# A change to a kernel

A Trainium2 kernel in Tile. Each change is traced through the code before it is run; then its result is given, and at the end why.

## The inputs

From the reference program:

~~~python
D_MODEL = 1024
BATCH = 1
SEQ = 512
DEPTH = 2
N_A_LAYERS = max(1, DEPTH // 2)
N_B_LAYERS = DEPTH - N_A_LAYERS
SSM_GROUP = 16
SSM_GROUPS = D_MODEL // SSM_GROUP
SSM_STATE = 64
STEP_MIN = 1e-3
STEP_MAX = 1e-1
N_HEADS = 16
QK_NOPE_DIM = 64
QK_ROPE_DIM = 32
QK_DIM = QK_NOPE_DIM + QK_ROPE_DIM
V_DIM = 64
Q_LORA_RANK = 384
KV_LORA_RANK = 256
ROPE_THETA = 10000.0
Q_BLOCK = 128
D_FF = -(-8 * D_MODEL // (3 * 256)) * 256
EPS = 1e-6
NEG_INF = -1e30
kernel_name = 'yoco_s5_mla_hybrid'
~~~

The reference program's inputs, by name, type and shape:

~~~text
x: float32 [1, 512, 1024]
positions: int32 [1, 512]
mix_norm: float32 [2, 1024]
ffn_norm: float32 [2, 1024]
ffn_w_gate_up: float32 [2, 1024, 5632]
ffn_w_down: float32 [2, 2816, 1024]
ssm_w_in: float32 [1, 1024, 1024]
ssm_lambda_re: float32 [1, 64, 64]
ssm_lambda_im: float32 [1, 64, 64]
ssm_log_step: float32 [1, 64]
ssm_b_re: float32 [1, 64, 64, 16]
ssm_b_im: float32 [1, 64, 64, 16]
ssm_c_re: float32 [1, 64, 16, 64]
ssm_c_im: float32 [1, 64, 16, 64]
ssm_d: float32 [1, 1024]
ssm_w_glu: float32 [1, 1024, 2048]
kv_in_norm: float32 [1024]
mla_w_kv_a: float32 [1024, 288]
mla_kv_a_norm: float32 [256]
mla_w_kv_b: float32 [256, 2048]
mla_k_nope_norm: float32 [64]
mla_k_rope_norm: float32 [32]
mla_w_q_a: float32 [1, 1024, 384]
mla_q_a_norm: float32 [1, 384]
mla_w_q_b: float32 [1, 384, 1536]
mla_q_nope_norm: float32 [1, 64]
mla_q_rope_norm: float32 [1, 32]
mla_w_o: float32 [1, 1024, 1024]
~~~

## The kernel

This version passes the check below. Parts that the changes do not touch are left out, as marked.

~~~python
from contextlib import ExitStack
import numpy as np
import concourse.bass as bass
from concourse import mybir
F32 = mybir.dt.float32
F32R = mybir.dt.float32r
BF16 = mybir.dt.bfloat16
I32 = mybir.dt.int32
AF = mybir.ActivationFunctionType
ALU = mybir.AluOpType
AX = mybir.AxisListType
PSUM = bass.MemoryType.PSUM
P = 128
D = 1024
S = 512
KD = D // P
DFF = 2816
KF = DFF // P
T = 4
C = S // T
NPAIR = 32
NCT = 8
PPC = NPAIR // NCT
# ... lines 24 to 27 left out
MAGIC = 12582912.0
LOG2E = 1.4426950408889634
PI = float(np.float32(np.pi))
def _round12(v):
    m, e = np.frexp(np.float64(v))
    return float(np.ldexp(np.round(m * 4096.0) / 4096.0, e))
INV1 = _round12(1.0 / (2.0 * np.pi))
INV2 = _round12(1.0 / (2.0 * np.pi) - INV1)
INV3 = float(np.float32(1.0 / (2.0 * np.pi) - INV1 - INV2))
LN2H = _round12(np.log(2.0))
LN2L = float(np.float32(np.log(2.0) - LN2H))
TWO_PI_DOWN = float(np.nextafter(np.float32(2.0 * np.pi), np.float32(0.0)))
TWO_PI_SAFE = TWO_PI_DOWN * (1.0 - 2.0 ** -22)
def const_table():
# ... lines 42 to 48 stand in the diff
    inv = np.float32(10000.0) ** (-np.arange(0, 32, 2, dtype=np.float32) / np.float32(32))
    cols["invfreq"] = np.broadcast_to(inv, (P, 16))
    cols["ones"] = np.ones((P, P))
    off, at, parts = {}, 0, []
    for n, a in cols.items():
        off[n] = (at, at + a.shape[1])
        at += a.shape[1]
        parts.append(np.asarray(a, np.float32))
    return np.concatenate(parts, axis=1), off
_CONST, _COFF = const_table()
TCARGS = {"schedule_with_timeline_sim": True}
class Trunk:
    def __init__(self, ctx, tc, a):
        self.ctx, self.tc, self.nc, self.a = ctx, tc, tc.nc, a
        nc = self.nc
        self.const = ctx.enter_context(tc.tile_pool(name="const", bufs=1))
        self.psp = ctx.enter_context(tc.tile_pool(name="psp", bufs=1, space=PSUM))
        self.wp = ctx.enter_context(tc.tile_pool(name="wp", bufs=1))
        self.ct = self.const.tile([P, _CONST.shape[1]], F32, name="ctab")
        self.sm = self.const.tile([P, a["smalls"].shape[1]], F32, name="smalls")
        self.x = self.const.tile([P, KD, S], F32, name="x")
        self.hp = ctx.enter_context(tc.tile_pool(name="hp", bufs=1))
        self.eps = self.const.tile([P, 1], F32, name="eps")
        nc.vector.memset(self.eps, EPS)
        self.halfpi = self.const.tile([P, 1], F32, name="halfpi")
        nc.vector.memset(self.halfpi, float(np.pi / 2))
    def c(self, n):
        lo, hi = _COFF[n]
        return self.ct[:, lo:hi]
# ... lines 78 to 81 left out
        at = 0
# ... lines 83 to 86 left out
    def ps(self, tag="ps"):
        i = self.nb[tag].pop(0)
        self.nb[tag].append(i)
        return self.psp.tile([P, 512], F32, name="ps_" + tag, tag=f"bank{i}")
    def weights(self, src, shape, gain=None, pieces=1):
        nc = self.nc
        cols = int(np.prod(shape))
        w = self.wp.tile([P, 1024], F32, name="w", bufs=2)[:, :cols]
        wh = self.wp.tile([P, 1024], F32R, name="wh", bufs=3)[:, :cols]
        wl = self.wp.tile([P, 1024], F32R, name="wl", bufs=3)[:, :cols]
        for i in range(pieces):
            c = slice(i * cols // pieces, (i + 1) * cols // pieces)
            nc.sync.dma_start(out=w[:, c], in_=src[:, c])
        if gain is not None:
            m = cols // gain.shape[1]
            wv = w.rearrange("p (k m) -> p k m", m=m)
            nc.gpsimd.tensor_tensor(out=wv, in0=wv, in1=gain.unsqueeze(2).broadcast_to([P, gain.shape[1], m]), op=ALU.mult)
        for i in range(pieces):
            c = slice(i * cols // pieces, (i + 1) * cols // pieces)
            nc.scalar.activation(out=wh[:, c], in_=w[:, c], func=AF.Copy)
# ... lines 107 to 119 left out
    def products(self, outs, ws, hs, split=False):
        n = len(hs)
        for ks in ((range(n - 1), range(n - 1, n)) if split else (range(n),)):
# ... lines 123 to 125 left out
    def split(self, hi, lo, src, gain=None):
        nc = self.nc
        if gain is None:
            nc.scalar.activation(out=hi, in_=src, func=AF.Copy)
            nc.vector.tensor_tensor(out=lo, in0=src, in1=hi.bitcast(F32), op=ALU.subtract)
        else:
            nc.scalar.activation(out=hi, in_=src, func=AF.Copy, scale=gain)
            nc.vector.scalar_tensor_tensor(out=lo, in0=src, scalar=gain, in1=hi.bitcast(F32), op0=ALU.mult, op1=ALU.subtract)
    def rsqrt(self, pool, out, src, scale, tag):
# ... lines 135 to 139 left out
        v.tensor_scalar(out=x, in0=src, scalar1=scale, scalar2=EPS, op0=ALU.mult, op1=ALU.add)
# ... lines 141 to 146 left out
    def round_off(self, out, src, scale=1.0):
        v = self.nc.vector
        v.tensor_scalar(out=out, in0=src, scalar1=scale, scalar2=MAGIC, op0=ALU.mult, op1=ALU.add)
        v.tensor_scalar(out=out, in0=out, scalar1=-MAGIC, scalar2=None, op0=ALU.add)
    def exp_exact(self, pool, out, src, tag):
# ... lines 152 to 158 left out
        v.tensor_scalar(out=x, in0=src, scalar1=-87.0, scalar2=88.0, op0=ALU.max, op1=ALU.min)
        self.round_off(n, x, LOG2E)
# ... lines 161 to 168 left out
    def turns(self, pool, x, tag):
# ... lines 170 to 180 left out
        self.round_off(n, f)
# ... lines 182 to 187 left out
        self.round_off(n, p)
        v.tensor_tensor(out=p, in0=f, in1=n, op=ALU.subtract)
        v.tensor_tensor(out=p, in0=p, in1=s, op=ALU.add)
        return f, s, p
    def sincos(self, sin, cos, turns):
        nc = self.nc
        nc.scalar.activation(out=sin, in_=turns, func=AF.Sin, scale=TWO_PI_SAFE)
        nc.scalar.activation(out=turns, in_=turns, func=AF.Abs)
        nc.scalar.activation(out=cos, in_=turns, func=AF.Sin, scale=-TWO_PI_SAFE, bias=self.halfpi)
    def load(self):
        nc, a = self.nc, self.a
# ... lines 199 to 208 stand in the diff
        nc.scalar.activation(out=sq, in_=self.x[:, k, :] if src is None else src, func=AF.Square)
        nc.gpsimd.tensor_tensor(out=acc, in0=acc, in1=sq, op=ALU.add)
        return acc
    def normed(self, gain, name):
        hs, acc = [], None
        for k in range(KD):
            h = self.pair(k, name)
            self.split(h[0], h[1], self.x[:, k], None if gain is None else self.s(gain)[:, k:k + 1])
            acc = self.sumsq(k, acc=acc)
            hs.append(h)
        return hs, acc
    def s5(self):
        tc, nc, a = self.tc, self.nc, self.a
        with ExitStack() as st:
            self.banks(g=4, x=4)
            with ExitStack() as inner:
                zs, gps = self.s5_core(inner)
            for m in range(KD):
                if m >= 2:
                    gps = []
                    for gsel in range(2):
                        w = self.weights(a["w_glu"][2 * m + gsel], (KD, P))
                        ps = self.ps("x")
                        for k in range(KD):
                            self.mm3(ps, (w[0][:, k], w[1][:, k]), zs[k], k == 0, k == KD - 1)
                        gps.append(ps)
                val, gate = gps[2 * m:2 * m + 2] if m < 2 else gps
                sg = self.hp.tile([P, S], F32, name="sg", tag="sq", bufs=2)
# ... lines 237 to 239 left out
    def s5_core(self, st):
        tc, nc, a = self.tc, self.nc, self.a
        v, g = nc.vector, nc.gpsimd
        sp = st.enter_context(tc.tile_pool(name="s5s", bufs=1))
# ... lines 244 to 250 left out
        w_in[1] = [self.weights(a["w_in"][2 + hf], (4, 256)) for hf in range(2)]
        bcs_ = {}
        def load_bc(t):
            bcs_[t] = sp.tile([P, 4, 2 * PPC, 16], F32, name="bc", bufs=3)
# ... lines 255 to 257 left out
        for k in range(KD):
            h = [z.rearrange("p (i c) -> p i c", i=T) for z in self.pair(k, "s")]
            self.split(h[0], h[1], self.x[:, k].rearrange("p (c i) -> p i c", i=T), self.s("mix0")[:, k:k + 1])
            hs.append(h)
        cp = st.enter_context(tc.tile_pool(name="s5c", bufs=2))
        sqs = []
        for k in range(KD):
            if k % 2 == 0:
                two = cp.tile([P, 2, S], F32, name="xsq", tag=("z", "z", "pc", "qc")[k // 2], bufs=2 if k < 4 else 1)
            sqs.append(two[:, k % 2])
            nc.scalar.activation(out=sqs[k], in_=self.x[:, k], func=AF.Square)
        def t32(n, *more):
            return sp.tile([P, NPAIR, *more], F32, name=n)
        def tt(out, x, y, op, eng=v):
            eng.tensor_tensor(out=out, in0=x, in1=y, op=op)
        M_, A_, S_ = ALU.mult, ALU.add, ALU.subtract
        lr, li = self.s("lam_re"), self.s("lam_im")
        step = t32("step")
        self.exp_exact(sp, step, self.s("log_step"), "e")
        th, ls, dr = t32("th"), sp.tile([P, 2, NPAIR], F32, name="ls"), sp.tile([P, 2, NPAIR], F32, name="dr")
        tt(th, li, step, M_)
        tt(ls[:, 0], lr, step, M_)
        v.tensor_scalar(out=ls[:, 1], in0=ls[:, 0], scalar1=float(T), scalar2=None, op0=M_)
        self.exp_exact(sp, dr.rearrange("p a b -> p (a b)"), ls.rearrange("p a b -> p (a b)"), "d")
        decay, rho = dr[:, 0], dr[:, 1]
        f1, s1, ph = self.turns(sp, th, "t")
        F4, n1 = t32("F4"), t32("n1")
        v.tensor_scalar(out=F4, in0=f1, scalar1=float(T), scalar2=None, op0=M_)
        self.round_off(n1, F4)
        tt(F4, F4, n1, S_)
# ... lines 288 to 301 stand in the diff
        g.memset(Ai[:, :, 0:1], 0.0)
        tt(Ar[:, :, 1], decay, cs, M_)
        tt(Ai[:, :, 1], decay, sn, M_)
        mm = cp.tile([P, 4, NPAIR, T], F32, name="mm", tag="Y", bufs=1)
        mm = [mm[:, j] for j in range(4)]
        def cmul(orr, oi, ar, ai, br, bi):
            n = orr.shape[2]
            q = [m[:, :, 0:n] for m in mm]
            tt(q[0], ar, br, M_)
            tt(q[1], ai, bi, M_)
            tt(q[2], ar, bi, M_, g)
            tt(q[3], ai, br, M_, g)
            tt(orr, q[0], q[1], S_)
            tt(oi, q[2], q[3], A_, g)
        def bT(x, n):
            return x.broadcast_to([P, NPAIR, n])
        cmul(Ar[:, :, 2:3], Ai[:, :, 2:3], Ar[:, :, 1:2], Ai[:, :, 1:2], Ar[:, :, 1:2], Ai[:, :, 1:2])
        cmul(Ar[:, :, 3:5], Ai[:, :, 3:5], bT(Ar[:, :, 2:3], 2), bT(Ai[:, :, 2:3], 2), Ar[:, :, 1:3], Ai[:, :, 1:3])
        den, am, fr, fi = t32("den"), t32("am"), t32("fr", 1), t32("fi", 1)
        m1, m2 = t32("n2"), t32("n3")
        tt(m1, lr, lr, M_, g)
        tt(m2, li, li, M_, g)
        tt(den, m1, m2, A_, g)
        v.reciprocal(out=den, in_=den)
        v.tensor_scalar(out=am, in0=Ar[:, :, 1], scalar1=-1.0, scalar2=None, op0=A_)
        for f, x, y, op in ((fr, am, Ai[:, :, 1], A_), (fi, Ai[:, :, 1], am, S_)):
            tt(m1, x, lr, M_)
            tt(m2, y, li, M_)
            tt(m1, m1, m2, op)
            tt(f[:, :, 0], m1, den, M_)
        cmul(Gr, Gi, bT(fr, T), bT(fi, T), Ar[:, :, 0:T], Ai[:, :, 0:T])
        ArS, AiN, GrS, GiS = (sp.tile([P, NCT * 2, 2, 2 * n], F32, name=m) for m, n in (("ArS", T + 1), ("AiN", T + 1), ("GrS", T), ("GiS", T)))
        for o, x, n, signs in ((ArS, Ar, T + 1, (1.0, -1.0)), (AiN, Ai, T + 1, (-1.0, -1.0)), (GrS, Gr, T, (1.0, 1.0)), (GiS, Gi, T, (-1.0, 1.0))):
            for c in range(2):
                nc.scalar.activation(out=o[:, :, c], in_=x.rearrange("p (a e) j -> p a (e j)", e=2), func=AF.Copy, scale=signs[c])
        DI = sp.tile([P, 2 * NCT, 32], F32, name="DI")
        tt(DI, self.s("dskip").unsqueeze(2).broadcast_to([P, 2 * NCT, 32]),
# ... lines 339 to 355 stand in the diff
                w_in[q] = [self.weights(a["w_in"][2 * q + hf], (4, 256)) for hf in range(2)]
            if i2 == 0:
                Us[q] = cp.tile([P, 4 * PPC, T, 16], F32, name="U")
            ups = self.ps(tag)
            for j in range(2):
                for k in range(KD):
                    w = w_in[q][k // 4]
                    i = 2 * i2 + j
                    self.mm3(ups[:, j * 256:(j + 1) * 256], (hs[k][0][:, i, :], hs[k][1][:, i, :]),
                             (w[0][:, k % 4, :], w[1][:, k % 4, :]), k == 0, k == KD - 1)
            halves[half] = ups
        def evacuate(half):
            q, i2 = divmod(half, 2)
            ups = halves.pop(half)
            for j in range(2):
                i = 2 * i2 + j
                nc.scalar.activation(out=Us[q][:, :, T - 1 - i, :], in_=ups[:, j * 256:(j + 1) * 256].rearrange("p (a k) -> p a k", k=16),
                                     func=AF.Copy, scale=rs[:, i:i + 1])
        def coefs(t):
            bc = bcs_.pop(t)
            if t + 3 < NCT:
                load_bc(t + 3)
            def weigh(o, j, n, re, im):
                def bb(x):
                    return x.unsqueeze(2).broadcast_to([P, 2 * PPC, n, 16])
                def gg(x):
                    return x[:, 2 * t:2 * t + 2].rearrange("p a c (e j) -> p (a c e) j", e=2).unsqueeze(3).broadcast_to([P, 2 * PPC, n, 16])
# ... lines 383 to 426 stand in the diff
                    for c in range(2):
                        for e in range(2):
                            for g2 in range(2):
                                h = slice(64 * g2, 64 * g2 + 64)
                                r = 4 * q + 2 * c + e
# ... lines 432 to 438 stand in the diff
                nc.tensor.matmul(out=kps[g2][:, 0:128].rearrange("p (a u k) -> p a u k", a=2, u=T)[:, :, 0:2, :], lhsT=self.c("places")[h],
                                 rhs=DI[h, 2 * t:2 * t + 2].rearrange("p a (u k) -> p a u k", u=2), start=False, stop=True, skip_group_check=True)
            for g2 in range(2):
                k4 = kps[g2][:, 0:128].rearrange("p (a u k) -> p a u k", a=2, u=T)
                for e in range(2):
# ... lines 444 to 450 stand in the diff
            for r in range(4):
                nc.tensor.transpose(out=ps_w[:, r * P:(r + 1) * P], in_=W[:, r], identity=ident)
            WT = cp.tile([P, 2, 2, P], F32, name="WT")
            nc.scalar.activation(out=WT.rearrange("p a b c -> p (a b c)"), in_=ps_w, func=AF.Copy)
            coef[t]["WT"] = WT
        def turn_u(t):
            uT = cp.tile([P, 2, 2, C], F32, name="uT")
            ps_u = self.ps("x")
            U = Us[t // 2].rearrange("p (a e) i k -> p a (e i k)", e=2)
            for r in range(4):
                nc.tensor.transpose(out=ps_u[:, r * C:(r + 1) * C], in_=U[:, 4 * (t % 2) + r], identity=ident)
            nc.scalar.activation(out=uT.rearrange("p a b c -> p (a b c)"), in_=ps_u, func=AF.Copy)
# ... lines 463 to 469 stand in the diff
            for q in range(2):
                for c in range(2):
                    for g2 in range(2):
                        for e in range(2):
                            h = slice(64 * e, 64 * e + 64)
                            nc.tensor.matmul(out=ps_v[e][64 * g2:64 * g2 + 64, (2 * q + c) * C:(2 * q + c + 1) * C],
                                             lhsT=WT[h, q, c, 64 * g2:64 * g2 + 64], rhs=uT[h, q, g2], start=True, stop=True)
            pc, qc = (cp.tile([P, 2, PPC, C], F32, name=n, bufs=1) for n in ("pc", "qc"))
            for e in range(2):
                vv = ps_v[e].rearrange("p (a c k) -> p c a k", a=2, c=2)
                for o, w in ((pc, Cs), (qc, Sn)):
                    tt(o[:, :, 2 * e:2 * e + 2], vv, w[:, 2 * e:2 * e + 2].unsqueeze(1).broadcast_to([P, 2, 2, C]), M_)
            z = cp.tile([P, 2, PPC, C], F32, name="z")
            tt(z[:, 0], pc[:, 0], qc[:, 1], A_)
            tt(z[:, 1], pc[:, 1], qc[:, 0], S_)
            for c in range(2):
                v.tensor_tensor_scan(out=z[:, c].rearrange("p a b -> p (a b)"), data0=RH[b].rearrange("p a b -> p (a b)"),
                                     data1=z[:, c].rearrange("p a b -> p (a b)"), initial=0.0, op0=M_, op1=A_)
            n = C - 1
            xc, xs = (cp.tile([P, 2, PPC, C], F32, name="x" + m, tag=m, bufs=1) for m in ("pc", "qc"))
            for o, w in ((xc, Cs), (xs, Sn)):
                tt(o[:, :, :, :n], z[:, :, :, :n], w[:, :, :n].unsqueeze(1).broadcast_to([P, 2, PPC, n]), M_)
            tt(X[b][:, 0, :, 1:], xc[:, 0, :, :n], xs[:, 1, :, :n], S_)
# ... lines 493 to 524 stand in the diff
                evacuate(2 * t + 4)
                evacuate(2 * t + 5)
        def later_p(half):
            if half < 8:
                project(half, "g")
        def partial(k):
            if k == 0:
                gps.extend(self.ps("g") for _ in range(4))
            w = self.weights(a["w_glu4"][k], (4, P))
            for m in range(4):
                self.mm3(gps[m], (w[0][:, m], w[1][:, m]), zs[k], k == 0, k == KD - 1)
        project(0)
        project(1)
        for k in range(1, 5):
            tt(sqs[0], sqs[0], sqs[k], A_, g)
        for k in range(6, 8):
            tt(sqs[5], sqs[5], sqs[k], A_)
        rps = self.ps("g")
        for i in range(T):
            for k in (0, 5):
                nc.tensor.matmul(out=rps[:, i:i + 1], lhsT=sqs[k].rearrange("p (c i) -> p i c", i=T)[:, i], rhs=self.c("ones")[:, 0:1],
                                 start=k == 0, stop=k == 5)
        rs = sp.tile([P, T], F32, name="rs")
        self.rsqrt(sp, rs, rps[:, 0:T], 1.0 / D, "n")
        evacuate(0)
        evacuate(1)
# ... lines 551 to 574 stand in the diff
        tc, nc, a = self.tc, self.nc, self.a
        v = nc.vector
        wgu, wd = a[f"w_gu{l}"], a[f"w_down{l}"]
        with ExitStack() as st:
            self.banks(ps=8)
            fp = st.enter_context(tc.tile_pool(name=f"ffn{l}", bufs=1))
            ah = [fp.tile([P, S], F32R, name=f"ah{k}") for k in range(KF)]
            al = [fp.tile([P, S], F32R, name=f"al{k}") for k in range(KF)]
            hs, acc = self.normed(f"ffn{l}", "f")
            rstd = fp.tile([P, S], F32, name="rstd")
            for j in range(KF):
                ws = [self.weights(wgu[2 * j + half], (KD, P)) for half in range(2)]
                pss = [self.ps() for half in range(2)]
                self.products(pss, ws, hs, split=j == 0)
                if j == 0:
                    sp = self.ps()
                    nc.tensor.matmul(out=sp, lhsT=self.c("ones"), rhs=acc, start=True, stop=True)
                    with tc.tile_pool(name=f"fr{l}", bufs=1) as rp:
                        self.rsqrt(rp, rstd, sp, 1.0 / D, "fr")
                    tp = st.enter_context(tc.tile_pool(name=f"ft{l}", bufs=2))
                gt = tp.tile([P, S], F32, name="gt")
                sg = tp.tile([P, S], F32, name="sg")
                v.tensor_tensor(out=gt, in0=pss[0], in1=rstd, op=ALU.mult)
                nc.scalar.activation(out=sg, in_=gt, func=AF.Silu)
                ut = tp.tile([P, S], F32, name="ut")
                v.tensor_tensor(out=ut, in0=pss[1], in1=rstd, op=ALU.mult)
                v.tensor_tensor(out=ut, in0=ut, in1=sg, op=ALU.mult)
                self.split(ah[j], al[j], ut)
            for m in range(KD):
# ... lines 604 to 608 left out
                for c in (slice(0, S),) if out is None or m < KD - 1 else (slice(0, S // 2), slice(S // 2, S)):
                    v.tensor_tensor(out=self.x[:, m, c], in0=self.x[:, m, c], in1=ps[:, c], op=ALU.add)
                    if out is not None:
                        nc.sync.dma_start(out=out[:, m, c], in_=self.x[:, m, c])
    def mla(self):
        tc, nc, a = self.tc, self.nc, self.a
        v, g = nc.vector, nc.gpsimd
        M_, A_, S_ = ALU.mult, ALU.add, ALU.subtract
        ident = self.c("ident")
        def tt(out, x, y, op, eng=v):
            eng.tensor_tensor(out=out, in0=x, in1=y, op=op)
        with ExitStack() as st:
            self.banks(a=4, po=1, s=3)
            hs, acc = self.normed(None, "m")
            lp = st.enter_context(tc.tile_pool(name="mlal", bufs=1))
            self.qp = st.enter_context(tc.tile_pool(name="mlaq", bufs=2))
            ip = st.enter_context(tc.tile_pool(name="mlai", bufs=1))
            pos = ip.tile([P, 4], I32, name="pos")
            nc.scalar.dma_start(out=pos, in_=a["positions"])
            posf = ip.tile([P, 4], F32, name="posf")
            v.tensor_copy(out=posf, in_=pos)
            ang = ip.tile([P, 4, 16], F32, name="ang")
            tt(ang, posf.unsqueeze(2).broadcast_to([P, 4, 16]), self.c("invfreq").unsqueeze(1).broadcast_to([P, 4, 16]), M_)
            _, _, ph = self.turns(ip, ang, "a")
            sn = ip.tile([P, 4, 16], F32, name="sn")
            cs = ip.tile([P, 4, 16], F32, name="cs")
            self.sincos(sn, cs, ph)
            tabs = {}
            for w in ("q", "k"):
                gn = self.s(w + "rope")
                for n, tab, half in (("c1", cs, 0), ("s2", sn, 1), ("s1", sn, 0), ("c2", cs, 1)):
                    z = lp.tile([P, 4, 16], F32, name=f"rt{w}{n}")
                    tt(z, tab, gn[:, 16 * half:16 * half + 16].unsqueeze(1).broadcast_to([P, 4, 16]), M_)
# ... lines 642 to 645 left out
            g.tensor_copy(out=identb, in_=ident)
            low = {}
            sacc = {}
            kr_raw = ip.tile([32, S], F32, name="krraw")
            specs = [(n, m) for n, nt in (("kr", 1), ("kv", 2), ("q", 3)) for m in range(nt)]
            def project(group):
                ws = [self.weights(a["w_" + n + "_a"][m], (KD, 32 if n == "kr" else P), self.s("mix1" if n == "q" else "kvin")) for n, m in group]
                pss = [self.ps("a") for _ in group]
                self.products([ps[0:32] if n == "kr" else ps for ps, (n, m) in zip(pss, group)], ws, hs, len(group) > 1)
                for ps, (n, m) in zip(pss, group):
                    if n == "kr":
                        nc.scalar.activation(out=kr_raw, in_=ps[0:32], func=AF.Copy)
                        continue
                    ch = lp.tile([P, S], F32R, name=f"{n}h{m}")
# ... lines 660 to 666 stand in the diff
                    nc.tensor.matmul(out=cps[:, b:b + 1], lhsT=z[:, b * P:(b + 1) * P], rhs=self.c("ones")[:, 0:1], start=True, stop=True)
                return cps[:, 0:4]
            def factors(j, n, dim):
                tr = ip.tile([P, 4], F32, name="tr" + n)
                v.scalar_tensor_tensor(out=tr, in0=columns(sacc[n]), scalar=1.0 / dim, in1=rs2, op0=M_, op1=M_)
                self.rsqrt(ip, tr, tr, 1.0, "r" + n)
                tt(tf[:, j], tr, rs, M_)
                if j == 1:
                    v.tensor_copy(out=tf[:, 2], in_=tf[:, 1])
                for i, hd in ((0, 64),) if j == 0 else ((1, 64), (2, 32)):
# ... lines 677 to 680 left out
            self.rsqrt(ip, rs, columns(acc), 1.0 / D, "r1")
            rs2 = ip.tile([P, 4], F32, name="rs2")
# ... lines 683 to 691 left out
            for b in range(4):
                nc.tensor.transpose(out=kps[:, 32 * b:32 * b + 32], in_=kr_raw[:, b * P:(b + 1) * P], identity=ident[0:32, 0:32])
            kr = ip.tile([P, 4, 32], F32, name="kr")
            v.tensor_copy(out=kr.rearrange("p a b -> p (a b)"), in_=kps[:, 0:128])
            krs = ip.tile([P, 4, 32], F32, name="krs")
            tt(krs, kr, kr, M_)
            kss = ip.tile([P, 4], F32, name="kss")
            v.reduce_sum(out=kss, in_=krs, axis=AX.X)
            v.scalar_tensor_tensor(out=kss, in0=kss, scalar=1.0 / 32, in1=rs2, op0=M_, op1=M_)
            ksr = ip.tile([P, 4], F32, name="ksr")
            self.rsqrt(ip, ksr, kss, 1.0, "r3")
            tt(ksr, ksr, rs, M_)
            tt(kr, kr, ksr.unsqueeze(2).broadcast_to([P, 4, 32]), M_)
            krot = lp.tile([P, 4, 32], F32, name="krot")
            t1 = ip.tile([P, 4, 16], F32, name="t1")
            t2 = ip.tile([P, 4, 16], F32, name="t2")
            tt(t1, kr[:, :, 0:16], tabs["k", "c1"], M_)
            tt(t2, kr[:, :, 16:32], tabs["k", "s2"], M_)
            tt(krot[:, :, 0:16], t1, t2, S_)
            tt(t1, kr[:, :, 0:16], tabs["k", "s1"], M_)
            tt(t2, kr[:, :, 16:32], tabs["k", "c2"], M_)
            tt(krot[:, :, 16:32], t1, t2, A_)
            self.attention(low, krot, tabs, tf, tfs, maskb, identb)
    def attention(self, low, krot, tabs, tf, tfs, maskb, identb):
        tc, nc, a = self.tc, self.nc, self.a
        v, g = nc.vector, nc.gpsimd
        M_, A_, S_ = ALU.mult, ALU.add, ALU.subtract
        ident = self.c("ident")
        def tt(out, x, y, op, eng=v):
            eng.tensor_tensor(out=out, in0=x, in1=y, op=op)
# ... lines 722 to 724 left out
        def open_quarter(qt):
# ... lines 726 to 729 left out
            Vt = qp.tile([P, 4, 2, 192], F32, name="Vt", bufs=3)
            ss = qp.tile([P, 3, 4, 4], F32, name="ss")
            g.memset(Vt[:, :, :, 64:128], 0.0)
            g.tensor_copy(out=Kt[:, :, :, 64:96], in_=krot.unsqueeze(2).broadcast_to([P, 4, 4, 32]))
            quarters[qt] = (wkv, wq, Kt, Qt, Vt, ss)
        def proj_kv(qt, b):
            wkv, wq, Kt, Qt, Vt, ss = quarters[qt]
            tk = slice(b * P, (b + 1) * P)
# ... lines 738 to 741 left out
            nc.scalar.activation(out=Kt[:, b, :, 0:64], in_=pk4[:, 0], func=AF.Copy)
            nc.scalar.activation(out=Vt[:, b].rearrange("p a (c d) -> p a c d", c=3)[:, :, 0::2, :],
                                 in_=pk4[:, 1].rearrange("p (a c) d -> p a c d", a=2), func=AF.Copy, scale=tf[:, 0, b:b + 1])
            sq = self.hp.tile([P, S], F32, name="sqk", tag="sq", bufs=2)[:, 0:256].rearrange("p (h d) -> p h d", h=4)
            tt(sq, Kt[:, b, :, 0:64], Kt[:, b, :, 0:64], M_, g)
            v.reduce_sum(out=ss[:, 0, b], in_=sq, axis=AX.X)
        def proj_q(qt, b):
            wkv, wq, Kt, Qt, Vt, ss = quarters[qt]
            tk = slice(b * P, (b + 1) * P)
# ... lines 751 to 754 left out
            nc.scalar.activation(out=Qt[:, b], in_=pq3, func=AF.Copy)
            sq2 = self.hp.tile([P, S], F32, name="sqq", tag="sq", bufs=2)[:, 0:384].rearrange("p (h d) -> p h d", h=4)
            nc.scalar.activation(out=sq2, in_=Qt[:, b], func=AF.Square)
            v.reduce_sum(out=ss[:, 1, b], in_=sq2[:, :, 0:64], axis=AX.X)
            v.reduce_sum(out=ss[:, 2, b], in_=sq2[:, :, 64:96], axis=AX.X)
        def scales(qt, js):
# ... lines 761 to 763 left out
            j = slice(js[0], js[-1] + 1)
            tt(ss[:, j], ss[:, j], tfs[:, j].unsqueeze(3).broadcast_to([P, n, 4, 4]), M_)
            self.rsqrt(qp, sc.rearrange("p a b c -> p (a b c)"), ss[:, j].rearrange("p a b c -> p (a b c)"), 1.0, f"r4{n}")
            tt(sc, sc, tf[:, j].unsqueeze(3).broadcast_to([P, n, 4, 4]), M_)
            return sc
        def scaled(z, lo, hi, sc, eng):
            tt(z[:, :, :, lo:hi], z[:, :, :, lo:hi], sc.unsqueeze(3).broadcast_to([P, 4, 4, hi - lo]), M_, eng)
# ... lines 771 to 788 left out
            o = qp.tile([96, S], F32, name=w + "T")
# ... lines 790 to 812 left out
        def turn_p(h, kbs, eng):
            bank = self.ps("a")
            at = 0
            for kb in kbs:
                for i in range(kb, 4):
                    nc.tensor.transpose(out=bank[:, at + (i - kb) * P:at + (i - kb + 1) * P], in_=heads[h, "p"][i][:, kb * P:(kb + 1) * P],
                                        identity=ident)
# ... lines 820 to 823 left out
            else:
                nc.scalar.activation(out=pt, in_=bank[:, 0:at], func=AF.Copy)
            at = 0
            for kb in kbs:
                heads[h, "t", kb] = pt[:, at:at + S - kb * P]
                at += S - kb * P
        def values(h):
# ... lines 831 to 835 left out
            for kb in range(4):
                nc.tensor.matmul(out=po[:, kb * P:], lhsT=Vt[:, kb, pr, 64 * e:64 * e + 128], rhs=heads[h, "t", kb],
                                 start=e == 0 and kb == 0, stop=e == 1 and kb == 3)
            if e == 1:
                j = h // 2
                os.append(self.pair(j, "o"))
                self.split(os[j][0], os[j][1], po)
# ... lines 843 to 888 left out
        for m in range(KD):
# ... lines 890 to 892 left out
            tt(self.x[:, m], self.x[:, m], ps, A_)
def kmaj(w, kt=P):
    K, N = w.shape
    return w.reshape(K // kt, kt, N).transpose(1, 0, 2)
def layout(i):
    f = {k: np.asarray(v) for k, v in i.items()}
    o = {"consts": _CONST}
    o["xT"] = f["x"][0].T.reshape(KD, P, S).transpose(1, 0, 2)
    def gn(z):
        return z.reshape(NPAIR, P).T
# ... lines 903 to 905 left out
    sm["log_step"] = gn(np.repeat(f["ssm_log_step"][0][:, None], 64, axis=1))
    z = f["ssm_d"][0].reshape(2 * NCT, 2, 2, 16).transpose(2, 1, 3, 0)
    sm["dskip"] = np.stack([z, z], axis=1).reshape(P, 2 * NCT)
    for n, z in (("mix0", f["mix_norm"][0]), ("mix1", f["mix_norm"][1]), ("ffn0", f["ffn_norm"][0]), ("ffn1", f["ffn_norm"][1]),
                 ("kvin", f["kv_in_norm"]), ("kva", f["mla_kv_a_norm"]), ("qa", f["mla_q_a_norm"][0])):
        sm[n] = z.reshape(-1, P).T
    one = np.ones(32, np.float32)
    for n in "qk":
        z = f[f"mla_{n}_nope_norm"].reshape(-1)
        sm[n + "nope"] = np.concatenate([z, one, one])[:, None]
        sm[n + "rope"] = np.broadcast_to(f[f"mla_{n}_rope_norm"].reshape(-1), (P, 32))
    off, at, parts = {}, 0, []
    for n, z in sm.items():
        off[n] = (at, at + z.shape[1])
        at += z.shape[1]
        parts.append(z)
    o["smalls"] = np.concatenate(parts, axis=1)
    bc = [f["ssm_b_re"][0], f["ssm_b_im"][0], f["ssm_c_re"][0].transpose(0, 2, 1), f["ssm_c_im"][0].transpose(0, 2, 1)]
    bc = [z.reshape(NCT, 2, 2, P, 16) for z in bc]
    bc = [np.stack([bc[i], bc[j]], axis=2) for i, j in ((0, 1), (1, 0), (2, 3), (3, 2))]
    o["ssm_bc"] = np.stack(bc).reshape(4, NCT, 2 * PPC, P, 16).transpose(1, 3, 0, 2, 4)
    w = f["ssm_w_in"][0].reshape(D, 2 * NCT, 2, 2, 16).transpose(0, 1, 3, 2, 4).reshape(2, 4, P, 4, 256)
    o["w_in"] = w.transpose(3, 0, 2, 1, 4).reshape(8, P, 1024)
# ... lines 929 to 935 stand in the diff
        w = mslabs(f["ffn_w_gate_up"][l])
        o[f"w_gu{l}"] = np.stack([w[:KF], w[KF:]], axis=1).reshape(2 * KF, P, KD * P)
        o[f"w_down{l}"] = mslabs(f["ffn_w_down"][l])
    o["positions"] = f["positions"][0].reshape(4, P).T
    w = f["mla_w_kv_a"]
    o["w_kv_a"] = mslabs(w[:, :RKV])
    o["w_kr_a"] = kmaj(w[:, RKV:]).reshape(1, P, KD * 32)
    o["w_q_a"] = mslabs(f["mla_w_q_a"][0])
    w = f["mla_w_kv_b"].reshape(2, P, 4, 4, 2, 64)
    o["w_kv_b"] = w.transpose(2, 1, 0, 4, 3, 5).reshape(4, P, 1024)
    w = f["mla_w_q_b"][0].reshape(3, P, 4, 384)
    o["w_q_b"] = w.transpose(2, 1, 0, 3).reshape(4, P, 1152)
    o["w_o"] = mslabs(f["mla_w_o"][0])
    return {n: np.ascontiguousarray(z) for n, z in o.items()}, off
# ... lines 950 to 962 left out
_OUT = (P, KD, S)
def kernel(**inputs):
# ... lines 965 to 975 left out
    return np.ascontiguousarray(y.transpose(2, 1, 0).reshape(1, S, D))
~~~

## The check

Each version is built for the chip and then run in the instruction-level simulator with its race detector on. The run must end, and the outputs must be finite and agree with the reference within bounds. A version can fail by a data race, a semaphore race, a deadlock, NaN or inf, wrong values, a read of memory that it has not written, or a refusal by the build. The simulator fills memory that was never written with NaN and refuses most reads of bytes that still belong to an earlier tile. Tile gives a tile its slot at its first write; tiles of one tag take their slots in the order in which the code first writes them, while other ready work may be reordered; a deadlock over slots is found when the kernel is built.

## Change 1, to the kernel above

~~~diff
--- before.py
+++ after.py
@@ -42,7 +42,8 @@
     p = np.arange(P)
     cols = {}
     cols["ident"] = np.eye(P)
-    cols["kvec"] = np.broadcast_to(np.concatenate([np.arange(16), 16 * np.arange(8)]), (P, 24))
+    cols["chunk"] = np.broadcast_to(np.arange(C), (P, C))
+    cols["pairrow"] = (p[:, None] % 4 == np.arange(PPC)[None, :]) & (p[:, None] % 32 < np.where(p[:, None] % 64 < 32, 4, 8))
     cols["places"] = ((p[:, None] // 16) % 2 == p[None, :] // 64) & ((p[:, None] // 32) % 2 == (p[None, :] // 16) % 2) & (p[:, None] % 16 == p[None, :] % 16)
     cols["kdelta"] = (p[:, None] % 16 == np.arange(32)[None, :] % 16) & ((p[:, None] // 32) % 2 == 1 - np.arange(32)[None, :] // 16)
     cols["causal"] = np.where(np.arange(P)[None, :] <= p[:, None], 0.0, -1e30)
@@ -199,10 +200,10 @@
         nc.sync.dma_start(out=self.sm, in_=a["smalls"])
     def pair(self, k, name):
         return [self.hp.tile([P, S], F32R, name=f"{name}{x}{k}", tag=f"h{x}{k}") for x in "hl"]
-    def sumsq(self, k, src=None, acc=None, n="acc"):
+    def sumsq(self, k, src=None, acc=None, n="acc", pool=None):
         nc = self.nc
         if k == 0:
-            acc = self.hp.tile([P, S], F32, name=n)
+            acc = (pool or self.hp).tile([P, S], F32, name=n)
             nc.scalar.activation(out=acc, in_=self.x[:, k, :] if src is None else src, func=AF.Square)
             return acc
         sq = self.hp.tile([P, S], F32, name="sq", bufs=2)
@@ -288,14 +289,24 @@
         v.tensor_scalar(out=s1, in0=s1, scalar1=float(T), scalar2=None, op0=M_)
         phi = t32("phi")
         tt(phi, F4, s1, A_)
-        phh = sp.tile([P, NPAIR], F32R, name="phh")
+        phs = sp.tile([P, NCT // 2, 2, 2, 32], F32, name="phs")
+        g.memset(phs, 0.0)
+        p3 = [sp.tile([P, NPAIR], F32R, name=f"ph{j}") for j in range(3)]
         phl = t32("phl")
-        v.tensor_copy(out=phh, in_=phi)
-        phf = phh.bitcast(F32)
-        tt(phl, F4, phf, S_)
+        v.tensor_copy(out=p3[0], in_=phi)
+        tt(phl, F4, p3[0].bitcast(F32), S_)
         tt(phl, phl, s1, A_)
+        v.tensor_copy(out=p3[1], in_=phl)
+        tt(p3[2], phl, p3[1].bitcast(F32), S_)
+        for j in range(3):
+            for b in range(2):
+                nc.scalar.activation(out=phs[:, :, b, min(j, 1), 4 * (j == 2):4 * (j == 2) + 4].rearrange("p a (e q) -> p a q e", e=2),
+                                     in_=p3[j].bitcast(F32).rearrange("p (a b q e) -> p a b q e", b=2, q=2, e=2)[:, :, b], func=AF.Copy)
+        counts = sp.tile([P, PPC, C], F32R, name="counts")
+        tt(counts, self.c("chunk").unsqueeze(1).broadcast_to([P, PPC, C]), self.c("pairrow").unsqueeze(2).broadcast_to([P, PPC, C]), M_, g)
+        negident = sp.tile([P, P], BF16, name="negident")
+        nc.scalar.activation(out=negident, in_=self.c("ident"), func=AF.Copy, scale=-1.0)
         sn, cs = t32("sn"), t32("cs")
-        bsn, bcs = t32("bsn", 24), t32("bcs", 24)
         self.sincos(sn, cs, ph)
         Ar, Ai, Gr, Gi = t32("Ar", T + 1), t32("Ai", T + 1), t32("Gr", T), t32("Gi", T)
         g.memset(Ar[:, :, 0:1], 1.0)
@@ -339,17 +350,18 @@
            self.c("kdelta").unsqueeze(1).broadcast_to([P, 2 * NCT, 32]), M_, g)
         NB = 2
         Wz = [sp.tile([P, 2 * PPC, 5, 16], F32, name=f"Wz{i}") for i in range(NB)]
-        Tb = [sp.tile([P, 2, 2, 2, T, 16], F32, name=f"Tb{i}") for i in range(3)]
+        Tb = [sp.tile([P, 2, 2, T, 2, 16], F32, name=f"Tb{i}") for i in range(NB)]
+        E2 = [sp.tile([P, 4, 2, T + 1, 2, 16], F32, name=f"E{i}") for i in range(NB)]
         X = [sp.tile([P, 2, PPC, C], F32, name=f"X{i}") for i in range(NB)]
         RH = [sp.tile([P, PPC, C], F32, name=f"RH{i}") for i in range(NB)]
         for b in range(NB):
             g.memset(Wz[b], 0.0)
             g.memset(X[b][:, :, :, 0:1], 0.0)
             g.memset(RH[b][:, :, 0:1], 0.0)
-        for z in Tb:
+        for z in Tb + E2:
             g.memset(z, 0.0)
         ident = self.c("ident")
-        Us, halves, coef, states, zs, gps = {}, {}, {}, {}, [], []
+        Us, halves, coef, states, rotors, zs, gps = {}, {}, {}, {}, {}, [], []
         def project(half, tag="x"):
             q, i2 = divmod(half, 2)
             if q not in w_in:
@@ -383,44 +395,43 @@
                 ma, mb = (cp.tile([P, 2 * PPC, n, 16], F32, name="w" + z, tag="e" + z, bufs=1) for z in "ab")
                 tt(ma, bb(bc[:, j]), gg(re), M_)
                 tt(mb, bb(bc[:, j + 1]), gg(im), M_)
-                tt(o, ma, mb, A_)
-            W = cp.tile([P, 2 * PPC, T, 16], F32, name="W")
+                if o is not None:
+                    return tt(o, ma, mb, A_)
+                for e in range(2):
+                    tt(E2[t % NB][:, :, e, :, e], *(m.rearrange("p (a e) j k -> p a e j k", e=2)[:, :, e] for m in (ma, mb)), A_)
+            W = cp.tile([P, 2 * PPC, T, 16], F32, name="W", bufs=1)
             weigh(W, 0, T, GrS, GiS)
             nc.scalar.activation(out=Wz[t % NB][:, :, 1:5:2], in_=W[:, :, 0:1, :].broadcast_to([P, 2 * PPC, 2, 16]), func=AF.Copy)
-            E = cp.tile([P, 2 * PPC, T + 1, 16], F32, name="E", bufs=3)
-            weigh(E, 2, T + 1, ArS, AiN)
-            coef[t] = {"E": E, "W": W}
-        def base():
-            for hf in range(2):
-                hs16 = slice(16 * hf, 16 * hf + 16)
-                rt, ru, rv, rw = (cp.tile([P, 16, 24], F32, name="tab" + n, tag=n) for n in ("Sn", "Cs", "Sn", "Cs"))
-                kb = self.c("kvec").unsqueeze(1).broadcast_to([P, 16, 24])
-                def b24(x):
-                    return x[:, hs16].unsqueeze(2).broadcast_to([P, 16, 24])
-                tt(ru, kb, b24(phi), M_)
-                tt(rv, kb, b24(phl), M_, g)
-                tt(rw, kb, b24(phf), M_, g)
-                self.round_off(rt, ru)
-                tt(rt, rw, rt, S_)
-                tt(rt, rt, rv, A_)
-                self.sincos(bsn[:, hs16], bcs[:, hs16], rt)
+            weigh(None, 2, T + 1, ArS, AiN)
+            coef[t] = {"W": W}
+        def turn_ph():
+            ps_p = self.ps("x")
+            for r in range(4):
+                nc.tensor.transpose(out=ps_p[:, r * P:(r + 1) * P], in_=phs[:, r].rearrange("p b h k -> p (b h k)"), identity=ident)
+            turned = sp.tile([P, NCT // 2, P], F32R, name="turned")
+            nc.scalar.activation(out=turned.rearrange("p a b -> p (a b)"), in_=ps_p, func=AF.Copy)
+            return turned
         def rotor(t):
-            Sn = cp.tile([P, PPC, C], F32, name="Sn")
-            Cs = cp.tile([P, PPC, C], F32, name="Cs")
-            t1 = cp.tile([P, PPC, C], F32, name="t1", tag="pc", bufs=1)
-            t2 = cp.tile([P, PPC, C], F32, name="t2", tag="qc", bufs=1)
-            def pairs(x, e):
-                return x[:, t * PPC + e:(t + 1) * PPC:2]
-            for o, x, y in ((Cs, bcs, bcs), (t1, bsn, bsn), (Sn, bsn, bcs), (t2, bcs, bsn)):
-                for e in range(2):
-                    tt(o[:, 2 * e:2 * e + 2].rearrange("p a (b c) -> p a b c", b=8), pairs(x, e)[:, :, 0:16].unsqueeze(2).broadcast_to([P, 2, 8, 16]),
-                       pairs(y, e)[:, :, 16:24].unsqueeze(3).broadcast_to([P, 2, 8, 16]), M_)
-            tt(Cs, Cs, t1, S_, g)
-            tt(Sn, Sn, t2, A_, g)
-            coef[t].update(Sn=Sn, Cs=Cs)
+            r, h = t // 2, 64 * (t % 2)
+            cnt = counts.rearrange("p a b -> p (a b)")
+            allp, near = self.ps("x"), self.ps("x")
+            nc.tensor.matmul(out=allp, lhsT=turned[h:h + 64, r], rhs=cnt[h:h + 64], start=True, stop=True)
+            whole = cp.tile([P, PPC * C], BF16, name="whole", bufs=1)
+            v.tensor_scalar(out=whole, in0=allp, scalar1=MAGIC, scalar2=-MAGIC, op0=A_, op1=A_)
+            nc.tensor.matmul(out=near, lhsT=turned[h:h + 32, r], rhs=cnt[h:h + 32], start=True, stop=False)
+            nc.tensor.matmul(out=near, lhsT=negident, rhs=whole, start=False, stop=False)
+            nc.tensor.matmul(out=near, lhsT=turned[h + 32:h + 64, r], rhs=cnt[h + 32:h + 64], start=False, stop=True)
+            Sn = cp.tile([P, PPC, C], F32, name="Sn", bufs=4)
+            Cs = cp.tile([P, PPC, C], F32, name="Cs", bufs=4)
+            ab = cp.tile([P, PPC, C], F32, name="ab", tag="Y", bufs=1)
+            near = near.rearrange("p (a b) -> p a b", a=PPC)
+            nc.scalar.activation(out=Sn, in_=near, func=AF.Sin, scale=TWO_PI_SAFE)
+            nc.scalar.activation(out=ab, in_=near, func=AF.Abs)
+            nc.scalar.activation(out=Cs, in_=ab, func=AF.Sin, scale=-TWO_PI_SAFE, bias=self.halfpi)
+            rotors[t] = (Sn, Cs)
         def taps(t):
             b = t % NB
-            E = coef[t]["E"]
+            E = E2[t % NB]
             kps = [self.ps("x") for _ in range(2)]
             for odd in (1, 0):
                 for q in range(2):
@@ -432,7 +443,7 @@
                                 wz = Wz[b][h, r, (0 if odd else 1):(4 if odd else 5)]
                                 nc.tensor.matmul(out=kps[g2][64 * e:64 * e + 64, 64 * q + (0 if odd else 16):64 * q + 64],
                                                  lhsT=wz.rearrange("p i k -> p (i k)"),
-                                                 rhs=E[h, r, 0:(T if odd else T - 1)].rearrange("p a b -> p (a b)"),
+                                                 rhs=E[h, 2 * q + c, e, 0:(T if odd else T - 1), e],
                                                  start=odd == 1 and q == 0 and c == 0, stop=odd == 0 and c == 1, skip_group_check=True)
             for g2 in range(2):
                 h = slice(64 * g2, 64 * g2 + 64)
@@ -444,7 +455,7 @@
                     for ip in range(2):
                         h = slice(64 * e + 32 * ip, 64 * e + 32 * ip + 32)
                         n = 2 * ip + 2
-                        nc.scalar.activation(out=Tb[t % 3][h, :, g2, e, T - n:, :], in_=k4[h, :, 0:n, :], func=AF.Copy)
+                        nc.scalar.activation(out=Tb[t % NB][h, :, g2, T - n:, e], in_=k4[h, :, 0:n, :], func=AF.Copy)
         def turn_w(t):
             ps_w = self.ps("x")
             W = coef[t]["W"].rearrange("p (a e) i k -> p a (e i k)", e=2)
@@ -463,7 +474,7 @@
             states[t] = uT
         def scan(t):
             b = t % NB
-            Sn, Cs, WT, uT = coef[t]["Sn"], coef[t]["Cs"], coef[t]["WT"], states[t]
+            (Sn, Cs), WT, uT = rotors[t], coef[t]["WT"], states[t]
             nc.scalar.activation(out=RH[b][:, :, 1:].rearrange("p (e a) c -> p e a c", e=2),
                                  in_=rho[:, t * PPC:(t + 1) * PPC].rearrange("p (a e) -> p e a", e=2).unsqueeze(3).broadcast_to([P, 2, 2, C - 1]), func=AF.Copy)
             ps_v = [self.ps("x") for _ in range(2)]
@@ -493,32 +504,29 @@
             tt(X[b][:, 1, :, 1:], xc[:, 1, :, :n], xs[:, 0, :, :n], A_)
         def outputs(t):
             b = t % NB
-            uT, E = states[t], coef[t]["E"]
+            uT, E = states.pop(t), E2[t % NB]
             ps_y = [self.ps("x") for _ in range(2)]
-            for g2 in range(2):
+            def block(g2, q, j):
+                return ps_y[g2][64 * g2 + 32 * q:64 * g2 + 32 * q + 32, j * C:(j + 1) * C]
+            for j in range(T):
                 for q in range(2):
-                    nc.tensor.matmul(out=ps_y[g2][:, 128 * q:128 * q + 128], lhsT=uT[:, q, g2], rhs=Tb[t % 3][:, q, g2].rearrange("p e j k -> p (e j k)"),
-                                     start=q == 0, stop=False, skip_group_check=True)
-            for q in range(2):
+                    for g2 in range(2):
+                        nc.tensor.matmul(out=block(g2, q, j), lhsT=Tb[t % NB][:, q, g2, j].rearrange("p e k -> p (e k)"), rhs=uT[:, q, g2],
+                                         start=j == 0, stop=False, skip_group_check=True)
+            for j in range(T):
                 for e in range(2):
                     for c in range(2):
-                        for g2 in range(2):
-                            h = slice(64 * g2, 64 * g2 + 64)
-                            nc.tensor.matmul(out=ps_y[g2][:, 128 * q + 64 * e:128 * q + 64 * e + 64], lhsT=X[b][h, c, 2 * e + q],
-                                             rhs=E[h, 4 * q + 2 * c + e, 1:].rearrange("p j k -> p (j k)"),
-                                             start=False, stop=c == 1, skip_group_check=True)
-            Y = cp.tile([P, T, PPC, 2, 16], F32, name="Y", bufs=1)
+                        for q in range(2):
+                            for g2 in range(2):
+                                h = slice(64 * g2, 64 * g2 + 64)
+                                nc.tensor.matmul(out=block(g2, q, j), lhsT=E[h, 2 * q + c, e, 1 + j].rearrange("p e k -> p (e k)"),
+                                                 rhs=X[b][h, c, 2 * e + q], start=False, stop=e == 1 and c == 1, skip_group_check=True)
+            zf = cp.tile([P, S], F32, name="zf", tag="Y", bufs=1)
             for g2 in range(2):
-                nc.scalar.activation(out=Y.rearrange("p j a b k -> p a j b k")[:, :, :, g2], in_=ps_y[g2][:, 0:256].rearrange("p (a j k) -> p a j k", a=PPC, j=T),
-                                     func=AF.Gelu_apprx_tanh)
-            states[t] = Y
-        def turn_y(t):
-            Y = states[t]
-            ps_z = self.ps("x")
-            for j in range(T):
-                nc.tensor.transpose(out=ps_z[:, j * C:(j + 1) * C], in_=Y[:, j].rearrange("p a b k -> p (a b k)"), identity=ident)
+                h = slice(64 * g2, 64 * g2 + 64)
+                nc.scalar.activation(out=zf[h].rearrange("p (c j) -> p j c", j=T), in_=ps_y[g2][h].rearrange("p (j c) -> p j c", j=T), func=AF.Gelu_apprx_tanh)
             z = self.pair(t, "z")
-            self.split(*[y.rearrange("p (c j) -> p c j", j=T) for y in z], ps_z.rearrange("p (j c) -> p c j", j=T))
+            self.split(z[0], z[1], zf)
             zs.append(z)
         def later_u(t):
             if t < 2:
@@ -551,24 +559,26 @@
         for half in (2, 3):
             project(half)
             evacuate(half)
+        turned = turn_ph()
         coefs(0)
         turn_u(0)
         taps(0)
         turn_w(0)
-        base()
         rotor(0)
         scan(0)
         coefs(1)
-        taps(1)
-        turn_w(1)
+        for t in range(1, 4):
+            rotor(t)
         project(4, "g")
         project(5, "g")
-        coefs(2)
         for t in range(NCT):
-            for f, d in ((turn_u, 1), (later_u, 0), (rotor, 1), (scan, 1), (turn_w, 2), (later_p, 6), (outputs, 0),
-                         (taps, 2), (later_p, 7), (partial, -1), (turn_y, 0), (coefs, 3)):
+            for f, d in ((turn_u, 1), (turn_w, 1), (later_u, 0), (scan, 1), (taps, 1), (later_p, 6), (outputs, 0),
+                         (later_p, 7), (partial, -1), (coefs, 2)):
                 if 0 <= t + d < NCT and not (f is later_p and t):
                     f(t + d)
+            if t in (1, 3):
+                rotor(t + 3)
+                rotor(t + 4)
         partial(NCT - 1)
         return zs, gps
     def ffn(self, l, out=None):
@@ -660,7 +670,7 @@
                     cl = lp.tile([P, S], F32R, name=f"{n}l{m}")
                     self.split(ch, cl, ps, self.s(n + "a")[:, m:m + 1])
                     low.setdefault(n, []).append((ch, cl))
-                    sacc[n] = self.sumsq(m, ps, sacc.get(n), n + "acc")
+                    sacc[n] = self.sumsq(m, ps, sacc.get(n), n + "acc", ip)
             def columns(z):
                 cps = self.ps("s")
                 for b in range(4):
@@ -929,7 +939,7 @@
     def mslabs(w):
         K, N = w.shape
         return w.reshape(K // P, P, N // P, P).transpose(2, 1, 0, 3).reshape(N // P, P, (K // P) * P)
-    g = mslabs(f["ssm_w_glu"][0])
+    g = mslabs(f["ssm_w_glu"][0].reshape(NCT, 2, 2, 2, 16, 2 * D).transpose(0, 3, 1, 2, 4, 5).reshape(D, 2 * D))
     o["w_glu4"] = np.stack([g[0], g[KD], g[1], g[KD + 1]]).reshape(4, P, KD, P).transpose(2, 1, 0, 3).reshape(KD, P, 4 * P)
     o["w_glu"] = np.stack([g[:KD], g[KD:]], axis=1).reshape(2 * KD, P, KD * P)
     for l in range(2):
~~~

### Trace

1. Hunks in order.
- Constants: `kvec` out; `chunk` [P,128] and `pairrow` [P,4] in.
- `sumsq` takes a `pool`.
- New `phs` [P,4,2,2,32], `p3[0..2]`, `counts` (F32R), `negident` (BF16); `bsn`, `bcs` out.
- `Tb` reshaped, 3 → 2 buffers; persistent `E2[2]`, zeroed.
- `weigh` writes `E2`; `W` bufs=1; `base` replaced by `turn_ph`; `rotor` uses two "x" banks, `whole`, `Sn`/`Cs` bufs=4, `ab` on tag "Y".
- `taps` reads `E2`, writes `Tb[t % NB]`.
- `scan` reads `rotors[t]`.
- `outputs` computes the transposed result in 32-partition blocks; `zf` on tag "Y"; `turn_y` out.
- New schedule.
- MLA accumulators move to `ip`.
- `w_glu` rows permuted.

2. Phase table. `phs` is zeroed by `g.memset(phs, 0.0)`. Pair index is 8a+4b+2q+e, so t = 2a+b. The column inside the 32 is 2e+q, plus 4 for j=2. After the transpose, row 64b+32h+k holds: k=0..3 of h=0 the high part, k=0..3 of h=1 the middle part, k=4..7 of h=1 the low part. `pairrow` is 1 where p%4 equals the pair and p%32 < 4 (lower 32) or < 8 (upper 32), the same rows. `counts` row p, column (a,c) is c when p%4=a. So `allp[:, (a,c)]` = c·phi of pair a=2e+q, the order in which `scan` reads `w[:, 2*e:2*e+2]`. Indices agree.

3. Range of `near`. `whole` = round(c·phi) with c ≤ 127 and |phi| about 0.5, so |whole| ≤ 64, exact in bf16. `near` = c·hi − whole + c·(mid+lo) lies in about [−0.5, 0.5], as `TWO_PI_SAFE` needs. `whole` is taken from the full sum, so the excess is only rounding near 64, about 4e-6 turns. The margin 2^-22 is smaller than that; the Trainium skill does not say what Sin does just past π. A small possible risk.

4. Row tiles in `near`. For t=0, h=0: matmul 1 reads partitions 0:32 (row tile 0, 32 rows), matmul 2 `lhsT=negident` reads all 128, matmul 3 reads 32:64 (row tile 32). All write the same bank, all 128 partitions. The Trainium skill, "PSUM — Partial Sum Buffer", states that two TensorE writes from different row tiles of one tiling mode into one bank and quadrant collide, and that software must separate them. Does anything separate matmul 1 and 3? Matmul 2 occupies every row group and matmuls start and end in program order. Matmul 2 waits for `whole`, which waits for the `allp` matmul, issued before matmul 1; that wait does not prove matmul 1 complete. The full-array matmul in between is the only separation. Matmul 3 (row tile 32) directly follows matmul 2, a different tiling mode. This is a possible conflict, not a certain one.

5. Tile position for odd t. h=64: matmul 3 reads `turned[96:128]` and `cnt[96:128]`. The Trainium skill, "TensorE: Matmul & The Clock Gate", lists 0/32/64/96 as the start partitions and asks both operands to start at the row position; both start at 96. Legal. In `outputs`, `block` starts at 64·g2+32·q = 0, 32, 64, 96 with M = 32: legal column tiles.

6. F32R operands. `lhsT=turned`, `rhs=cnt` are both F32R, written by ScalarE and GpSimd with F32R outputs. Output starts at partition 0, M=128. The bf16 matmul pairs bf16 with bf16 and adds into fp32 PSUM; `whole` is a bf16 output of a rounding, not of an accumulation.

7. `outputs` accumulation. `start=j == 0`: for each (g2,q) the first matmul clears the bits of its own quadrant of bank `ps_y[g2]`; q=0 and q=1 are different quadrants. j=1..3 find clear bits in columns 128j.. and overwrite. The second loop adds. The second loop uses rows 64·g2.. into `ps_y[g2]`, so each bank sees one 64-row tile. All 512 columns of partitions `h` are written before Gelu reads `ps_y[g2][h]`; `zf` is written in both halves before `split`.

8. Values of `outputs`. `Tb[h, q, g2, T-n:, e]` on partitions 64e.. is block-diagonal in e, the other e' staying 0 from the memset; writes always hit the same positions. `E2[:, 2q+c, e, :, e]` is filled from `ma` index (a e) = 4q+2c+e, the old `r`. `lhsT=E[h, 2q+c, e, 1+j]` has 32 columns (e',k), nonzero only at e'=e. Output partition = 64·g2+32q+16e+k, order (g2,q,e,k). The old order was (q,e,g2,k). The transpose (0,3,1,2,4,5) of axes (t,q,e,g2,k,n) gives (t,g2,q,e,k,n). It matches, for both `w_glu4` and `w_glu`.

9. Two-buffer lifetimes. Prologue: coefs(0)→E2[0], taps(0)→Tb[0], coefs(1)→E2[1]. Trip 0: taps(1)→Tb[1], outputs(0) reads E2[0], Tb[0], X[0], then coefs(2) rewrites E2[0] and Wz[0]. Trip 3: taps(4) writes Tb[0], last read by outputs(2); outputs(3) reads E2[1], then coefs(5). Trip 7: only outputs(7), partial(6). Every overwrite follows the last read in program order.

10. `W` bufs=1. W(0) is read by turn_w(0) before coefs(1). W(1) is read by turn_w(1) in trip 0, before coefs(2). W(t+2) is read in trip t+1 ahead of coefs(t+3). No cycle.

11. `Sn`/`Cs` bufs=4. Prologue allocates 0..3. Trips 0 and 1 run scan(1), scan(2); rotor(4), rotor(5) need slots of 0 and 1, free. Trip 3 has run scan(4); rotor(6), rotor(7) need 2 and 3, free. scan(4) in trip 3 and scan(6) in trip 5 come after their rotors. Tag "Y": `mm`, then `ab` and `zf`, each read before the next is written in program order. `uT` (2 slots): uT(t+1) is written in trip t after outputs(t−1) released its slot.

12. `z = self.pair(t, "z")` shares tags with `hs[t]`. In trip 0, project(6) precedes outputs(0), project(7) follows and reads `hs[0]`. z(0) needs that slot; project(7) uses "g" banks and weights, not z(0). But `hs[0]` is released only after project(7), and `split(z)` waits on ScalarE. `w_in[3]` is loaded in project(6). The old order had turn_y(0) after later_p(7); now the write of z(0) precedes a read of `hs[0]` in program order. Ready work may be reordered, and project(7) needs nothing from z(0): its bank is rps's or earlier ("g" order: rps 0, halves 4,5,6 take 1,2,3, half 7 takes bank 0, released after `rsqrt`). No cycle, provided the scheduler lets the matmuls pass the stalled write, which the slot rule allows.

13. SBUF growth per partition: E2 2×5120, minus E 3×2560, Tb −2048, W −2048, Sn/Cs +8192, counts 2048, phs 2048, turned 2048, whole 1024, bsn/bcs −6144, consts +432, `hp` −4096 (kvacc, qacc to `ip`). Net about +4.2 KiB. The total cannot be formed, lines being left out. `ip` outlives `factors`, the reader of `sacc`.

14. Weighing. No certain fault is found. Possible ones, in order met: space or operand refusal at build (steps 6, 13), a slot stall (step 12), the row-tile conflict in `near` (step 4). The riskiest new access is matmul 3 of `near`, separated from row tile 0 by `nc.tensor.matmul(out=near, lhsT=negident, rhs=whole, ...)`. The forecast is a pass.

Verdict before the run: it passes the check (chance of passing: 57 in 100).

### Result

The version failed with a data race.

~~~text
PsumBankConflict: PSUM bank conflict (core 0): PE WRITE(ps_x_665) and the earlier PE WRITE(ps_x_665) both use PSUM bank 3, partitions 0-31, and nothing orders them: the earlier instruction is PE instruction #252 and engine PE is only synchronized with PE instructions through #247. PSUM collision: two Tensor Engine matmuls from different row tiles (stationary operands at SBUF partitions 0 and 32, tiling mode 32x128) write the same PSUM bank quadrant (partitions 0-127 and 0-127) without ordering. The PE array runs different row tiles of one tiling mode concurrently; on trn2 this is NRT error 1004 (PSUM_COLLISION) at 4 or more fp32 columns per matmul and silently wrong sums at 1-2 columns.
Prior Instruction I-669 :  PE Matmult wait:S[Activation_49]>=59 out=[dt.float32@ps_x_665_set:[[512, 128], [1, 512]]] in=[dt.float32r@counts_259_set:[[512, 32], [1, 512]], dt.float32r@turned_589_set:[[512, 32], [1, 128]]] start_tensor_calc=True stop_tensor_calc=False tile_size=(32, 128) tile_position=(0, 0) 
Current Instruction I-671 :  PE Matmult out=[dt.float32@ps_x_665_set:[[512, 128], [1, 512]]] in=[dt.float32r@counts_259_set+16384:[[512, 32], [1, 512]], dt.float32r@turned_589_set+16384:[[512, 32], [1, 128]]] start_tensor_calc=False stop_tensor_calc=True tile_size=(32, 128) tile_position=(32, 0)  update:S[PE_49]+=16
~~~

## Trying a fix

Step 4 named this pair: the matmuls on `turned[h:h+32]` (I-669, row tile 0) and `turned[h + 32:h + 64]` (I-671, row tile 32) both write `near`, bank 3. For the check, the `negident` matmul between them does not order them. Both parts need one row tile; packing `phs` by part provides it without more space.

~~~diff
--- before.py
+++ after.py
@@ -44,5 +44,5 @@
     cols["ident"] = np.eye(P)
     cols["chunk"] = np.broadcast_to(np.arange(C), (P, C))
-    cols["pairrow"] = (p[:, None] % 4 == np.arange(PPC)[None, :]) & (p[:, None] % 32 < np.where(p[:, None] % 64 < 32, 4, 8))
+    cols["pairrow"] = (p[:, None] % 4 == np.arange(PPC)[None, :]) & (p[:, None] % 32 < 8)
     cols["places"] = ((p[:, None] // 16) % 2 == p[None, :] // 64) & ((p[:, None] // 32) % 2 == (p[None, :] // 16) % 2) & (p[:, None] % 16 == p[None, :] % 16)
     cols["kdelta"] = (p[:, None] % 16 == np.arange(32)[None, :] % 16) & ((p[:, None] // 32) % 2 == 1 - np.arange(32)[None, :] // 16)
@@ -290,5 +290,5 @@
         phi = t32("phi")
         tt(phi, F4, s1, A_)
-        phs = sp.tile([P, NCT // 2, 2, 2, 32], F32, name="phs")
+        phs = sp.tile([P, NCT // 2, 4, 32], F32, name="phs")
         g.memset(phs, 0.0)
         p3 = [sp.tile([P, NPAIR], F32R, name=f"ph{j}") for j in range(3)]
@@ -301,6 +301,6 @@
         for j in range(3):
             for b in range(2):
-                nc.scalar.activation(out=phs[:, :, b, min(j, 1), 4 * (j == 2):4 * (j == 2) + 4].rearrange("p a (e q) -> p a q e", e=2),
-                                     in_=p3[j].bitcast(F32).rearrange("p (a b q e) -> p a b q e", b=2, q=2, e=2)[:, :, b], func=AF.Copy)
+                nc.scalar.activation(out=phs[:, 2 * b + min(j, 1), :, 4 * (j == 2):4 * (j == 2) + 4].rearrange("p a (e q) -> p a q e", e=2),
+                                     in_=p3[j].bitcast(F32).rearrange("p (b a q e) -> p b a q e", b=2, q=2, e=2)[:, b], func=AF.Copy)
         counts = sp.tile([P, PPC, C], F32R, name="counts")
         tt(counts, self.c("chunk").unsqueeze(1).broadcast_to([P, PPC, C]), self.c("pairrow").unsqueeze(2).broadcast_to([P, PPC, C]), M_, g)
@@ -408,18 +408,19 @@
             ps_p = self.ps("x")
             for r in range(4):
-                nc.tensor.transpose(out=ps_p[:, r * P:(r + 1) * P], in_=phs[:, r].rearrange("p b h k -> p (b h k)"), identity=ident)
+                nc.tensor.transpose(out=ps_p[:, r * P:(r + 1) * P], in_=phs[:, r].rearrange("p a k -> p (a k)"), identity=ident)
             turned = sp.tile([P, NCT // 2, P], F32R, name="turned")
             nc.scalar.activation(out=turned.rearrange("p a b -> p (a b)"), in_=ps_p, func=AF.Copy)
             return turned
         def rotor(t):
-            r, h = t // 2, 64 * (t % 2)
+            r, h = 2 * (t // 4), slice(32 * (t % 4), 32 * (t % 4) + 32)
             cnt = counts.rearrange("p a b -> p (a b)")
             allp, near = self.ps("x"), self.ps("x")
-            nc.tensor.matmul(out=allp, lhsT=turned[h:h + 64, r], rhs=cnt[h:h + 64], start=True, stop=True)
+            for j in range(2):
+                nc.tensor.matmul(out=allp, lhsT=turned[h, r + j], rhs=cnt[h], start=j == 0, stop=j == 1)
             whole = cp.tile([P, PPC * C], BF16, name="whole", bufs=1)
             v.tensor_scalar(out=whole, in0=allp, scalar1=MAGIC, scalar2=-MAGIC, op0=A_, op1=A_)
-            nc.tensor.matmul(out=near, lhsT=turned[h:h + 32, r], rhs=cnt[h:h + 32], start=True, stop=False)
+            nc.tensor.matmul(out=near, lhsT=turned[h, r], rhs=cnt[h], start=True, stop=False)
             nc.tensor.matmul(out=near, lhsT=negident, rhs=whole, start=False, stop=False)
-            nc.tensor.matmul(out=near, lhsT=turned[h + 32:h + 64, r], rhs=cnt[h + 32:h + 64], start=False, stop=True)
+            nc.tensor.matmul(out=near, lhsT=turned[h, r + 1], rhs=cnt[h], start=False, stop=True)
             Sn = cp.tile([P, PPC, C], F32, name="Sn", bufs=4)
             Cs = cp.tile([P, PPC, C], F32, name="Cs", bufs=4)
~~~

Every 32-row matmul of one `rotor(t)` now reads partitions from 32·(t % 4), so `near` and `allp` each see one row tile of that mode. The high part's k = 4..7 rows are zeros from the memset, so the wider `pairrow` adds nothing. Tile sizes stay equal. Remaining risks are faults the early stop hid: the Sin argument just past π of step 3, or a slot stall. A pass is likelier than not. Chance of passing: 77 in 100.

The patched version passed the check.

The run confirms that the check is satisfied once both 32-row matmuls into `near` start at partition 32·(t % 4); it was not run on a chip. The patch cures the fault: `rotor` has no second row tile of that size left for `near` or `allp`. It keeps the change whole, and gives up only the single 64-row matmul into `allp`, now two. The wider `pairrow` was not tested alone. Two sentences of the try go too far. "Both parts need one row tile" is too strict, since a wait that covers the first 32-row matmul would also order the pair. A deadlock over slots was not among the faults the early stop hid, since the build finds it and the failing version had been built.

## Why change 1 failed

The deciding rule is the one that step 4 took from the Trainium skill, "PSUM — Partial Sum Buffer": software must synchronize matmuls from different row tiles of one tiling mode that write one bank and quadrant. The full-array matmul between them did not count for the check. Before the change nothing had to protect these lines, because `base` and the old `rotor` built the tables without a matmul.

The skill gives error 1004 for such a collision. Whether a full-array matmul in between prevents it on a chip was not run.

The trace in hindsight. Step 4 saw that the wait on `whole` "does not prove matmul 1 complete". It then ended "a possible conflict, not a certain one", and step 14 counted the pair as "separated" by the `negident` matmul. The printed `rotor` has no dependency through another engine from the first 32-row matmul to the second, for any `t`, so the forecast should have been a failure by a data race.

Step 13 is miscounted: its listed items sum to 4016 bytes (3.9 KiB), not 4.2 KiB. It also omits `negident` (256) and `p3` less `phh` (256), which give 4528 bytes.

The patched version leaves the Sin margin and the F32R operand types as they were, and it passed, so steps 3 and 6 named no fault that the check finds. The `z` slot of step 12 gave no deadlock in the failing version either, since such a deadlock is found when the kernel is built and that version reached the simulator.

To carry over. When partial-row matmuls write one PSUM bank, as when a contraction is split into parts, list each matmul's start partition and row count. Two of the same tile size at different start partitions writing the same bank and quadrant need a real wait or an explicit drain between them, a common row tile or another bank; queue order and a full-array matmul between them did not satisfy the check.
